# A change to a kernel

A Trainium2 kernel in Tile. Each change is traced through the code before it is run; then its result is given, and at the end why.

## The inputs

From the reference program:

~~~python
D_MODEL = 1024
BATCH = 1
SEQ = 512
DEPTH = 2
N_MIXERS = 2
N_GLA_LAYERS = (DEPTH + 1) // 2
N_ATTN_LAYERS = DEPTH // 2
GRID_W = 64
GLA_HEADS = 4
GLA_KEY_DIM = D_MODEL // 2
GLA_VAL_DIM = D_MODEL
GLA_DK = GLA_KEY_DIM // GLA_HEADS
GLA_DV = GLA_VAL_DIM // GLA_HEADS
GLA_GATE_RANK = 16
GLA_GATE_NORMALIZER = 16.0
GLA_CHUNK = 64
GLA_IN_DIM = 2 * GLA_KEY_DIM + 2 * GLA_VAL_DIM + 2 * GLA_GATE_RANK
ATTN_HEAD_DIM = 128
ATTN_Q_HEADS = D_MODEL // ATTN_HEAD_DIM
ATTN_KV_HEADS = 2
ATTN_GROUP = ATTN_Q_HEADS // ATTN_KV_HEADS
ATTN_QKV_DIM = (ATTN_Q_HEADS + 2 * ATTN_KV_HEADS) * ATTN_HEAD_DIM
QUERY_BLOCK = 128
ROPE_THETA = 10000.0
ROPE_PAIRS_PER_AXIS = ATTN_HEAD_DIM // 4
D_FF = 2816
CONV_WIDTH = 3
NORM_EPS = 1e-6
kernel_name = 'hybrid_gla_gqa2drope_convffn_encoder'
_drawn_inputs = setup_inputs
def setup_inputs(seed: int = 0) -> dict:
    key = jax.random.key(seed)
    ks = jax.random.split(key, 20)
    nrm = lambda k, shape, s: jax.random.normal(k, shape, jnp.float32) * s
    NG, NA = N_GLA_LAYERS, N_ATTN_LAYERS
    return {
        'x': nrm(ks[0], (BATCH, SEQ, D_MODEL), 1.0),
        'norm_mix': 1.0 + nrm(ks[1], (DEPTH, D_MODEL), 0.01),
        'norm_ffn': 1.0 + nrm(ks[2], (DEPTH, D_MODEL), 0.01),
        'gla_w_in': nrm(ks[3], (NG, D_MODEL, GLA_IN_DIM), D_MODEL ** -0.5),
        'gla_w_gate_up_f': nrm(ks[4], (NG, GLA_GATE_RANK, GLA_KEY_DIM), GLA_GATE_RANK ** -0.5),
        'gla_b_gate_f': nrm(ks[5], (NG, GLA_KEY_DIM), 0.1),
        'gla_w_gate_up_b': nrm(ks[6], (NG, GLA_GATE_RANK, GLA_KEY_DIM), GLA_GATE_RANK ** -0.5),
        'gla_b_gate_b': nrm(ks[7], (NG, GLA_KEY_DIM), 0.1),
        'gla_norm': 1.0 + nrm(ks[8], (NG, GLA_DV), 0.01),
        'gla_w_out': nrm(ks[9], (NG, GLA_VAL_DIM, D_MODEL), GLA_VAL_DIM ** -0.5),
        'attn_w_qkv': nrm(ks[10], (NA, D_MODEL, ATTN_QKV_DIM), D_MODEL ** -0.5),
        'attn_q_norm': 1.0 + nrm(ks[11], (NA, ATTN_HEAD_DIM), 0.01),
        'attn_k_norm': 1.0 + nrm(ks[12], (NA, ATTN_HEAD_DIM), 0.01),
        'attn_w_out': nrm(ks[13], (NA, ATTN_Q_HEADS * ATTN_HEAD_DIM, D_MODEL),
                          (ATTN_Q_HEADS * ATTN_HEAD_DIM) ** -0.5),
        'ffn_w_up': nrm(ks[14], (DEPTH, D_MODEL, 2 * D_FF), D_MODEL ** -0.5),
        'ffn_w_conv': nrm(ks[15], (DEPTH, CONV_WIDTH, 2 * D_FF), CONV_WIDTH ** -0.5),
        'ffn_b_conv': nrm(ks[16], (DEPTH, 2 * D_FF), 0.01),
        'ffn_w_down': nrm(ks[17], (DEPTH, D_FF, D_MODEL), D_FF ** -0.5),
    }
def setup_inputs(seed=0):
    import zlib
    import numpy as np
    out = dict(_drawn_inputs(seed))
    spreads = {}
    factors = {'norm_mix': 4.313,
     'norm_ffn': 5.795,
     'gla_b_gate_f': 2.853,
     'gla_b_gate_b': 2.903,
     'gla_norm': 8.0,
     'attn_q_norm': 38.552,
     'attn_k_norm': 45.035,
     'ffn_b_conv': 16.48}
    for name, (base, spread) in spreads.items():
        noise = np.random.default_rng([zlib.crc32(name.encode()), seed]).standard_normal(out[name].shape)
        drawn = base * np.exp(spread * noise) if base else spread * noise
        out[name] = __import__('jax').numpy.asarray(drawn.astype(out[name].dtype))
    for name, factor in factors.items():
        out[name] = (out[name] * factor).astype(out[name].dtype)
    return out
~~~

## The kernel

This version passes the check below. Parts that the changes do not touch are left out, as marked.

~~~python
import collections
from contextlib import ExitStack
import concourse.bass as bass
from concourse import mybir
from concourse._compat import with_exitstack
from concourse.masks import make_identity, make_lower_triangular
F32 = mybir.dt.float32
F32R = mybir.dt.float32r
U8 = mybir.dt.uint8
AF = mybir.ActivationFunctionType
ALU = mybir.AluOpType
P = 128
S = 512
D = 1024
KC = D // P
NT = S // P
EPS = 1e-6
GH, DK, DV = 4, 128, 256
CHUNK = 64
QH, HD = 8, 128
DFF = 2816
FC = DFF // P
SEG_BANKS = (("acc", "acc", "pt", "pt"), ("s", "s", "acc", "acc"), ("acc", "pt", "pt", "s"), ("s", "acc", "acc", "acc"))
GATE_STEPS, GATE_LAG = (0, 2, 5, 7, 10, 12, 15, 17), 2
LAGS = (4, 6)
Q_STEPS = {1: (0, (4,) * 4), 2: (4, (3, 3, 2, 2, 2, 2, 2)), 3: (11, (2,) * 8)}
Q_READY = {1: (4, (3, 3, 2, 1, 1, 0, 1)), 2: (11, (3, 2, 2, 1, 1, 1, 0, 1)), 3: (19, (3, 2, 2, 1, 1, 1, 0, 1))}
O_STEPS = (22, 23, 25, 27, 29, 31, 32, 33, 34, 35, 36, 37)
PC_NORM = 0
PC_BG = PC_NORM + 32
PC_QK = PC_BG + 8
PC_N = PC_QK + 4
@with_exitstack
def hybrid_encoder_kernel(
    ctx: ExitStack,
# ... lines 36 to 42 left out
    scan_mask: bass.AP,
    w_vg: bass.AP,
    w_r: bass.AP,
    w_kq: bass.AP,
# ... lines 47 to 53 left out
):
    nc = tc.nc
    pe, act, dve, pool, sync = nc.tensor, nc.scalar, nc.vector, nc.gpsimd, nc.sync
    mm = pe.matmul
    cp = ctx.enter_context(tc.tile_pool(name="cp", bufs=1))
    sp = ctx.enter_context(tc.tile_pool(name="sp", bufs=1))
    pp = ctx.enter_context(tc.tile_pool(name="pp", bufs=1, space=bass.MemoryType.PSUM))
    uid = [0]
    def nm(s):
        uid[0] += 1
        return f"{s}{uid[0]}"
    PS = {"acc": 3, "s": 2, "pt": 2, "po": 1}
    def bank(tag, n):
        return pp.tile([P, S], F32, tag=tag, bufs=PS[tag], name=nm(n))
    def pair(tag, bufs, dt, n):
        return sp.tile([P, 2 * S], dt, tag=tag, bufs=bufs, name=nm(n))
    def big(dt, n):
        return pair("g", 22, dt, n)
    def tmp(tag, n, w=S):
        return sp.tile([P, w], F32, tag=tag, bufs={"u": 4, "t": 6, "sq": 3}[tag], name=nm(n))
    def tiny(w, n, tag="tiny"):
        return sp.tile([P, 8], F32, tag=tag, bufs={"tiny": 36, "tiny2": 4}[tag], name=nm(n))[:, :w]
    x = [cp.tile([P, S], F32, name=f"x{c}") for c in range(KC)]
    prm = cp.tile([P, PC_N], F32, name="prm")
    class Weights:
        def __init__(self):
            self.todo, self.made, self.raw, self.by_dma, self.pending = [], {}, {}, [], []
        def add(self, src):
            for i in range(src.shape[0]):
                self.todo += [(src, i, 0), (src, i, 1)]
        def make(self, key):
            src, i, h = key
            if h == 0 and (id(src), i) not in self.raw:
                t = sp.tile([P, 4 * S], F32, tag="raw", bufs=2, name=nm("raw"))
                sync.dma_start(t, src[i])
                self.raw[id(src), i] = t
            r = self.raw[id(src), i][:, h * 2 * S : (h + 1) * 2 * S]
            hi, lo = pair("wh", 3, F32R, "wh"), pair("wl", 3, F32R, "wl")
            if any(src is a and i < n for a, n in self.by_dma):
                act.activation(hi, r, AF.Copy)
                act.activation(lo, r, AF.Copy, scale=-1.0)
                self.pending.append((lo, r))
            else:
                self.split(hi, lo, r, 2 if src is w_vg and i < 2 else 1, src is w_vg and i == 0 and h == 0)
            self.made[id(src), i, h] = (hi, lo)
        def flush(self):
            for lo, r in self.pending:
                pool.dma_start(lo.bitcast(F32), r, accum_op=ALU.add)
            self.pending = []
        def split(self, hi, lo, r, pieces, first):
            n = 2 * S // pieces
            for q in range(pieces):
                sl = slice(q * n, (q + 1) * n)
                if first and q == 0:
                    dve.tensor_copy(hi[:, sl], r[:, sl])
                else:
                    act.activation(hi[:, sl], r[:, sl], AF.Copy)
                dve.tensor_tensor(lo[:, sl], r[:, sl], hi[:, sl].bitcast(F32), ALU.subtract)
        def half(self, src, n):
            key = (id(src), n // 2, n % 2)
            self.flush()
            while key not in self.made:
                self.make(self.todo.pop(0))
            if self.todo:
                self.make(self.todo.pop(0))
            return self.made.pop(key)
    W = Weights()
    up = [w_up[i] for i in range(2)]
    down = [w_down[i] for i in range(2)]
    for a in (w_vg, w_kq, w_gout, up[0], down[0]):
        W.add(a)
    qk_order = [w_akq[i : i + 1] for i in range(w_akq.shape[0])]
    for a in qk_order[:2] + [w_av] + qk_order[2:] + [w_aout, up[1], down[1]]:
        W.add(a)
    W.by_dma += [(a, 1) for a in qk_order + [w_av]] + [(w_aout, 2)]
    act.dma_start(prm, par)
    raw = [sp.tile([P, 4 * S], F32, tag="raw", bufs=2, name=f"first{i}") for i in range(2)]
    for c in range(KC):
        sync.dma_start(x[c], xT[c * P : (c + 1) * P, :])
        r = slice((c % 4) * S, (c % 4 + 1) * S)
        sync.dma_start(raw[c // 4][:, r], w_vg[c // 4, :, r])
        W.raw[id(w_vg), c // 4] = raw[c // 4]
    eye = tmp("sq", "eye")[:, :P]
    make_identity(nc, eye)
    identr = cp.tile([P, P], F32R, name="ident")
    dve.tensor_copy(identr, eye)
    ident = identr.bitcast(F32)
    two = tmp("u", "two")
    dve.memset(two[:, :P], 2.0 ** -5)
    dve.memset(two[:, P : 2 * P], -(2.0 ** -6))
    warm = bank("po", "warm")
    for i in range(8):
        mm(warm[:, :P], two[:, :P], two[:, P : 2 * P], start=i == 0, stop=i == 7)
    halfneg = cp.tile([P, 8], F32, name="halfneg")
    dve.tensor_copy(halfneg, warm[:, :8])
    ones = cp.tile([P, 1], F32, name="ones")
    dve.memset(ones, 1.0 / D)
    bd = cp.tile([P, 2], F32, name="bd")
    dve.memset(bd, 0.0)
    dve.memset(bd[0:64, 0:1], 1.0 / HD)
    dve.memset(bd[64:128, 1:2], 1.0 / HD)
    def rsqrt_eps(src, w, n, scale=None, tag="tiny"):
        t = tiny(w, n, tag)
        if scale is None:
            dve.tensor_scalar(t, src, EPS, None, ALU.add)
        else:
            dve.tensor_scalar(t, src, scale, EPS, ALU.mult, ALU.add)
        r = tiny(w, n, tag)
        pool.tensor_tensor(r, t, halfneg[:, :w], ALU.pow)
        return r
    def bcast_rows(cols):
        ps = bank("po", "bc")
        for j in range(NT):
            pe.transpose(ps[:, j * P : (j + 1) * P], cols[j], ident)
        return ps
    class Norm:
        def __init__(self, idx):
            self.idx = idx
            self.ss = None
            self.hl = [None] * KC
            self.done = 0
        def chunk(self, c, late=False):
            self.high(c)
            self.low(c)
            if not late:
                self.square(c)
        def weight(self, c):
            return prm[:, PC_NORM + self.idx * KC + c : PC_NORM + self.idx * KC + c + 1]
        def high(self, c):
            t = pair("xhl", 8, F32R, "xhl")
            act.activation(t[:, :S], x[c], AF.Copy, scale=self.weight(c))
            self.hl[c] = (t[:, :S], t[:, S:])
        def low(self, c):
            hi, lo = self.hl[c]
            dve.scalar_tensor_tensor(lo, x[c], self.weight(c), hi.bitcast(F32), ALU.mult, ALU.subtract)
        def square(self, c):
            q = tmp("sq", "sq")
            act.activation(q, x[c], AF.Square)
            if self.ss is None:
                self.ss = q
            else:
                dve.tensor_tensor(self.ss, self.ss, q, ALU.add)
            self.done += 1
        def tokens(self):
            assert self.done == KC
            ps = bank("po", "ms")
            for j in range(NT):
                mm(ps[:, j : j + 1], self.ss[:, j * P : (j + 1) * P], ones, start=True, stop=True)
            self.ms = ps[:, :NT]
            r = rsqrt_eps(self.ms, NT, "rtok")
            self.rtok = cp.tile([P, NT], F32, name=nm("rtok"))
            dve.tensor_copy(self.rtok, r)
        def rows(self):
            b = bcast_rows([self.rtok[:, j : j + 1].to_broadcast([P, P]) for j in range(NT)])
            self.R = sp.tile([P, S], F32, tag="R", bufs=1, name=nm("R"))
            dve.tensor_copy(self.R, b)
    def mm3(ps, wh, wl, mh, ml, start, stop):
        mm(ps, wh, mh, start=start, stop=False)
        mm(ps, wh, ml, start=False, stop=False)
        mm(ps, wl, mh, start=False, stop=stop)
    def feature_steps(wh, wl, hl, ps):
        for k in range(KC):
            sl = slice(k * P, (k + 1) * P)
            mm3(ps, wh[:, sl], wl[:, sl], *hl[k], k == 0, k == KC - 1)
            if k == 2:
                W.flush()
            yield
    def feature_tile(*a):
        for _ in feature_steps(*a):
            pass
    def token_steps(src, i0, hl, ps, width, per_half):
        for hf in range(KC // per_half):
            wh, wl = W.half(src, i0 + hf)
# ... lines 227 to 239 left out
    def token_tiles(*a):
        for _ in token_steps(*a):
            pass
    def out_steps(src, hl, nxt):
        pss, ws = {}, {}
        def part(ng, ks):
            if ng not in pss:
                pss[ng] = [bank("s" if ng % 2 else "acc", "op") for _ in range(2)]
            for k in ks:
                hf, kk = divmod(k, 4)
                if (ng, hf) not in ws:
                    ws[ng, hf] = W.half(src, ng * 2 + hf)
                wh, wl = ws[ng, hf]
                for i, (wt, mv) in enumerate(((wh, hl[k][0]), (wh, hl[k][1]), (wl, hl[k][0]))):
                    for n in range(2):
                        sl = slice((kk * 2 + n) * P, (kk * 2 + n + 1) * P)
                        mm(pss[ng][n], wt[:, sl], mv, start=k == 0 and i == 0, stop=k == KC - 1 and i == 2)
                W.flush()
                yield
        def end(ng):
            for n in range(2):
                c = ng * 2 + n
                dve.tensor_tensor(x[c], x[c], pss[ng][n], ALU.add)
                nxt.chunk(c)
        yield from part(0, range(6))
        yield from part(1, range(6))
        for ng in range(2):
            yield from part(ng, (6, 7))
            end(ng)
        for ng in (2, 3):
            yield from part(ng, range(KC))
            end(ng)
    def gla(norm, nxt):
# ... lines 273 to 281 left out
        g = [big(F32, "g") for _ in range(NT)]
        def seg(i, between=None):
            ps = [bank(tag, "vg") for tag in SEG_BANKS[i]]
            for n, _ in enumerate(token_steps(w_vg, i * 4, norm.hl, ps, S, 2)):
                if between is not None:
                    between(n)
            return ps
        def seg_out(ps, dst, h):
            for j in range(NT):
                o = dst[j][:, h * S : (h + 1) * S]
                r = norm.rtok[:, j : j + 1]
                dve.tensor_scalar(o, ps[j], r, None, ALU.mult)
        ps = seg(0)
# ... lines 295 to 300 left out
        smask = cp.tile([P, P], U8, name="smask")
# ... lines 302 to 304 left out
        cw = cp.tile([P, 2 * 2 * FC * 4], F32, name="cw")
        rraw = sp.tile([P, KC * 32], F32, tag="sq", bufs=3, name="rraw")
# ... lines 307 to 309 left out
        rw4 = rw.rearrange("p (k o c) -> p k o c", k=KC, o=4)
        act.activation(rw4[:, :, 0:3, :], rv.to_broadcast([P, KC, 3, 32]), AF.Copy)
        dve.tensor_tensor(rw4[:, :, 3:4, :], rv, rw4[:, :, 0:1, :].bitcast(F32), ALU.subtract)
        graw = sp.tile([P, 4 * S], F32, tag="raw", bufs=2, name="graw")
        for i in range(4):
            sync.dma_start(graw[i * 32 : (i + 1) * 32, : 2 * S], w_gate)
        gst = big(F32R, "gst")
        act.activation(gst, graw[:, : 2 * S], AF.Copy)
        pool.tensor_tensor(gst[64:96, :], graw[64:96, : 2 * S], gst[64:96, :].bitcast(F32), ALU.subtract)
        rp = bank("acc", "rp")
        for k in range(KC):
            for i in range(2):
                mm(rp, rw[:, k * P : (k + 1) * P], norm.hl[k][i], start=k == 0 and i == 0, stop=k == KC - 1 and i == 1)
        norm.rows()
        rf = tmp("u", "rf")
        dve.tensor_tensor(rf, rp, norm.R, ALU.mult)
        rst = sp.tile([P, S], F32R, tag="u", bufs=4, name="rst")
        act.activation(rst, rf, AF.Copy)
        dve.tensor_tensor(rst[32:64, :], rf[32:64, :], rst[32:64, :].bitcast(F32), ALU.subtract)
        EK, FK = {}, {}
        act.preload_act_table_set("natural_log_exp_and_others")
        def gate(n):
            h, d = divmod(n, 2)
            z = bank("po", "z")
            col = (d * GH + h) * P
            mm(z, gst[:, col : col + P], rst, start=True, stop=True)
            b = prm[:, PC_BG + d * GH + h : PC_BG + d * GH + h + 1]
            a = tmp("u", "ga")
            act.activation(a, z, AF.Abs, bias=b)
            m = tmp("u", "gm")
            dve.tensor_scalar(m, z, b, 0.0, ALU.add, ALU.min)
            act.activation(a, a, AF.Exp, scale=-1.0)
            act.activation(a, a, AF.Ln, bias=1.0)
            pool.tensor_tensor(m, m, a, ALU.subtract)
# ... lines 344 to 364 left out
        gates = [gate(n) for n in range(2 * GH)]
        def beside(n):
            for lag in (GATE_LAG, 0):
                if n - lag in GATE_STEPS:
                    next(gates[GATE_STEPS.index(n - lag)], None)
# ... lines 370 to 412 left out
            def upper():
                dve.copy_predicated(at3, msk, banks[1].rearrange("p (s c) -> p s c", c=P))
# ... lines 415 to 460 left out
        def tail(h):
            for c in (2 * h, 2 * h + 1):
                tp = bank("pt", "tp")
                for s in range(NT):
                    pe.transpose(tp[:, s * P : (s + 1) * P], g[s][:, c * P : (c + 1) * P], ident)
                t = pair("xhl", 8, F32R, "oT")
                act.activation(t[:, :S], tp, AF.Copy)
                dve.tensor_tensor(t[:, S:], tp, t[:, :S].bitcast(F32), ALU.subtract)
                oh[c] = (t[:, :S], t[:, S:])
        kqt = proj(0)
        for j in range(NT):
            act.activation(g[j], g[j], AF.Silu)
            pool.tensor_tensor(g[j].rearrange("p (h c) -> p h c", c=DV), g[j].rearrange("p (h c) -> p h c", c=DV),
                               gnw.rearrange("p (o c) -> p o c", o=1).to_broadcast([P, GH, DV]), ALU.mult)
        for h in range(GH):
            nxtk = proj(h + 1) if h + 1 < GH else None
            core(h, kqt, (lambda: tail(h - 1)) if h else None)
            kqt = nxtk
        sync.dma_start(cw, conv)
        osteps = out_steps(w_gout, oh, nxt)
        for _ in range(12):
            next(osteps)
        tail(GH - 1)
        for _ in osteps:
            pass
        return cw
    def ffn(layer, norm, cw, nxt):
        hl = []
        for m in range(FC):
            res, pss = [], []
            for t in range(2):
                ps = bank("s" if t else "acc", "up")
                feature_tile(*W.half(up[layer], 2 * m + t), norm.hl, ps)
                pss.append(ps)
                if m == 0 and t == 0:
                    norm.tokens()
                elif m == 0:
                    norm.rows()
            for t in range(2):
                ps = pss[t]
                cc = ((layer * 2 + t) * FC + m) * 4
                w = lambda i: cw[:, cc + i : cc + i + 1]
                u = tmp("u", "u")
                dve.tensor_tensor(u, ps, norm.R, ALU.mult)
                y = tmp("t", "y")
                act.activation(y, u, AF.Identity, scale=w(1), bias=w(3))
                dve.scalar_tensor_tensor(y[:, 1:], u[:, : S - 1], w(0), y[:, 1:], ALU.mult, ALU.add)
                dve.scalar_tensor_tensor(y[:, : S - 1], u[:, 1:], w(2), y[:, : S - 1], ALU.mult, ALU.add)
                res.append(y)
            act.activation(res[1], res[1], AF.Silu)
            dve.tensor_tensor(res[0], res[0], res[1], ALU.mult)
            t = big(F32R, "gu")
            act.activation(t[:, :S], res[0], AF.Copy)
            dve.tensor_tensor(t[:, S:], res[0], t[:, :S].bitcast(F32), ALU.subtract)
            hl.append((t[:, :S], t[:, S:]))
        cur, last = None, []
        for c in range(KC):
            ps = bank("acc", "dn")
            for k in range(FC):
                u = c * FC + k
                if u % 8 == 0:
                    cur = W.half(down[layer], u // 8)
                sl = slice((u % 8) * P, (u % 8 + 1) * P)
                if nxt is None and c == KC - 1 and k >= FC - 2:
                    last.append((cur[0][:, sl], cur[1][:, sl], *hl[k]))
                    continue
                mm3(ps, cur[0][:, sl], cur[1][:, sl], *hl[k], k == 0, k == FC - 1)
            for cols in (slice(0, S // 2), slice(S // 2, S)):
                for i, (wh, wl, mh, ml) in enumerate(last):
                    mm3(ps[:, cols], wh, wl, mh[:, cols], ml[:, cols], False, cols.stop == S and i == len(last) - 1)
            if nxt is not None or c < KC - 1:
                dve.tensor_tensor(x[c], x[c], ps, ALU.add)
                if nxt is not None:
                    nxt.chunk(c)
                else:
                    sync.dma_start(out[c * P : (c + 1) * P, :], x[c])
            else:
                for sl, queue in ((slice(0, S // 2), sync), (slice(S // 2, S), act)):
                    dve.tensor_tensor(x[c][:, sl], x[c][:, sl], ps[:, sl], ALU.add)
                    queue.dma_start(out[c * P : (c + 1) * P, sl], x[c][:, sl])
    def attention(norm, nxt):
        act.preload_act_table_set("natural_log_exp_and_others")
        cs = big(F32, "rope")
        sync.dma_start(cs, rope)
        cos, sin = cs[:, :S], cs[:, S:]
        eps = cp.tile([P, 2 * NT], F32, name="eps")
        eps = {1.0: eps[:, :NT], float(HD): eps[:, NT:]}
        by_block = lambda a: a.rearrange("p (j o) -> p j o", o=1).to_broadcast([P, NT, 2])
        by_two = lambda a: a.rearrange("p (j e) -> p j e", e=2)
        def scale_tok(sq, by, keep):
            ps = bank("pt", "hs")
            for j in range(NT):
                mm(ps[:, 2 * j : 2 * j + 2], sq[:, j * P : (j + 1) * P], bd, start=True, stop=True)
            t = tiny(8, "hs", "tiny2")
            dve.scalar_tensor_tensor(by_two(t), by_two(ps[:, :8]), by, by_block(eps[by]), ALU.mult, ALU.add)
            o = cp.tile([P, 8], F32, name=nm(keep))
            pool.tensor_tensor(o, t, halfneg, ALU.pow)
            return o
        def roped(i, wcol, by, keep, tag="acc"):
# ... lines 560 to 570 left out
            def turned(n):
                dst, src, w, tab = rt[n]
                dve.scalar_tensor_tensor(dst, src, w, tab, ALU.mult, ALU.mult)
# ... lines 574 to 587 left out
            def head(e):
                r = slice(64 * e, 64 * e + 64)
                sub.tensor_tensor(res[e][0:64, :], t[0][r, :], t[1][r, :], ALU.subtract)
                pool.tensor_tensor(res[e][64:128, :], t[2][r, :], t[3][r, :], ALU.add)
                return res[e]
            return head, sc
        def split(y, tile_):
            act.activation(tile_[:, :S], y, AF.Copy)
            dve.tensor_tensor(tile_[:, S:], y, tile_[:, :S].bitcast(F32), ALU.subtract)
        def whole(gen):
            while True:
                try:
                    next(gen)
                except StopIteration as e:
                    return e.value
# ... lines 603 to 616 left out
        def qpair(i, tag="acc"):
            head, sc = yield from roped(1 + i, PC_QK, float(HD), "qsc", tag)
            for e in range(2):
                y = head(e)
                yield
                t = big(F32R, "q")
                split(y, t)
                heads[2 * i + e] = (t, sc, e)
                yield
        def run(gen, n):
            for _ in range(n):
                next(gen)
# ... lines 629 to 638 left out
        kk = whole(kg)
        run(qg, 2)
        ps = [bank("acc" if j < 2 else "pt", "av") for j in range(NT)]
# ... lines 642 to 656 left out
        def scores(h, j):
            qt, sc, e = heads[h]
            kt = kk[h // 4]
            js = slice(j * P, (j + 1) * P)
            s = bank("s", "s")
            mm3(s, qt[:, js], qt[:, S + j * P : S + (j + 1) * P], kt[:, :S], kt[:, S:], True, True)
            scj = sc[:, 2 * j + e : 2 * j + e + 1]
            mx, nb, sm, rc = (tiny(1, n) for n in ("mx", "nb", "sm", "rc"))
            dve.reduce_max(mx, s, axis=mybir.AxisListType.X)
            dve.tensor_scalar(nb, mx, scj, -1.0, ALU.mult, ALU.mult)
            p = tmp("t", "p")
            act.activation(p, s, AF.Exp, scale=scj, bias=nb, accum_out=sm)
            probs[h, j] = (p, sm, rc)
        def shares(h, j):
            p, sm, rc = probs[h, j]
            dve.reciprocal(rc, sm)
            dve.tensor_scalar(p, p, rc, None, ALU.mult)
            probs[h, j] = p
        def copy(h, j):
            t = sp.tile([P, S], F32R, tag="t", bufs=6, name=nm("pr"))
            act.dma_start(t.bitcast(F32), probs[h, j])
            probs[h, j] = t
        def turn(h, j):
            hf, i = divmod(j, 2)
            if i == 0:
                pts[h, hf] = tuple(big(F32R, n).rearrange("p (k q) -> p k q", q=256) for n in ("pth", "ptl"))
            ph3, pl3 = pts[h, hf]
            p = probs.pop((h, j))
            tp = bank("pt", "pt")
            for k in range(NT):
                pe.transpose(tp[:, k * P : (k + 1) * P].bitcast(F32R), p[:, k * P : (k + 1) * P], identr)
            isl = slice(i * P, (i + 1) * P)
            tp3 = tp.rearrange("p (k q) -> p k q", q=P)
            act.activation(ph3[:, :, isl], tp3, AF.Copy)
            dve.tensor_tensor(pl3[:, :, isl], tp3, ph3[:, :, isl].bitcast(F32), ALU.subtract)
        def mix(h, hf):
            ph3, pl3 = pts.pop((h, hf))
            vo = (h // 4) * HD
            if hf == 0:
                pos[h] = bank("po", "po")
            dst = pos[h][:, hf * 256 : (hf + 1) * 256]
            for k in range(NT):
                vsl = slice(k * 256 + vo, k * 256 + vo + HD)
                mm3(dst, vh[:, vsl], vl[:, vsl], ph3[:, k, :], pl3[:, k, :], k == 0, k == NT - 1)
            if hf == 1:
                t = big(F32R, "oT") if h < 4 else pair("xhl", 8, F32R, "oT")
                split(pos[h], t)
                oh[h] = (t[:, :S], t[:, S:])
# ... lines 705 to 715 left out
        for t in range(len(blocks) + LAG2):
            if t < len(blocks):
                scores(*blocks[t])
            if 1 <= t <= len(blocks):
                copy(*blocks[t - 1])
            for g in plan[t]:
                next(g, None)
            if LAG <= t < len(blocks) + LAG:
                turn(*blocks[t - LAG])
            if t < len(blocks):
                shares(*blocks[t])
            if t >= LAG2:
                h, j = blocks[t - LAG2]
                if j % 2 == 1:
                    mix(h, j // 2)
        whole(osteps)
    norms = [Norm(i) for i in range(4)]
    cw = gla(norms[0], norms[1])
    ffn(0, norms[1], cw, norms[2])
    attention(norms[2], norms[3])
    ffn(1, norms[3], cw, None)
def _layout(inputs):
    import numpy as np
    i = {k: np.asarray(v) for k, v in inputs.items()}
    con = np.ascontiguousarray
    a = {}
    a["xT"] = con(i["x"][0].T)
    fm = lambda w: w.reshape(-1, P).T
    q, k = i["attn_q_norm"][0], i["attn_k_norm"][0]
    dup = lambda w: np.concatenate([w, w])[:, None]
    a["par"] = con(np.concatenate(
        [fm(i["norm_mix"][0]), fm(i["norm_ffn"][0]), fm(i["norm_mix"][1]), fm(i["norm_ffn"][1]),
         fm(i["gla_b_gate_f"][0]), fm(i["gla_b_gate_b"][0]),
         dup(q[:64]), dup(q[64:]), dup(k[:64]), dup(k[64:])], axis=1))
    cv = np.concatenate([i["ffn_w_conv"], i["ffn_b_conv"][:, None, :]], axis=1)
    a["conv"] = con(cv.reshape(2, 4, 2 * FC, P).transpose(3, 0, 2, 1).reshape(P, -1))
    a["gla_norm"] = con(np.broadcast_to(i["gla_norm"][0], (P, DV)))
    wg = np.zeros((32, 1024), np.float32)
    wg[:16, :512] = i["gla_w_gate_up_f"][0]
    wg[16:, 512:] = i["gla_w_gate_up_b"][0]
    a["w_gate"] = wg
    inv = (10000.0 ** (-np.arange(32) / 32)).astype(np.float32)
    row = np.repeat(np.arange(8, dtype=np.float32), 64)
    col = np.tile(np.arange(64, dtype=np.float32), 8)
    ang = np.concatenate([row[:, None] * inv, col[:, None] * inv], axis=1).T.astype(np.float64)
    ang = np.concatenate([ang, ang])
    a["rope"] = con(np.concatenate([np.cos(ang), np.sin(ang)], axis=1).astype(np.float32))
    sm = np.ones((P, S + 1), np.float32)
    sm[:, ::CHUNK] = 0.0
    a["scan_mask"] = sm
    w = i["gla_w_in"][0]
    ks = lambda m: m.reshape(m.shape[0] // P, P, -1)
    vg = ks(w[:, 1024:3072]).reshape(2, 4, P, 4, S)
    a["w_vg"] = con(vg.transpose(3, 0, 2, 1, 4).reshape(8, P, 4 * S))
    a["w_r"] = con(ks(w[:, 3072:]).transpose(1, 0, 2).reshape(P, KC * 32))
    qk = ks(w[:, :1024]).reshape(KC, P, 2, GH, P)[:, :, ::-1]
    a["w_kq"] = con(qk.transpose(3, 1, 2, 0, 4).reshape(GH, P, 4 * S))
    def outw(m):
        return con(ks(m).reshape(KC, P, 4, 2, P).transpose(2, 1, 0, 3, 4).reshape(4, P, 4 * S))
    a["w_gout"] = outw(i["gla_w_out"][0])
    w = i["attn_w_qkv"][0]
    def halves(m):
        n = m.shape[1] // 256
        t = m.reshape(KC, P, n, 2, 2, 64)
        return t.transpose(2, 1, 4, 0, 3, 5).reshape(n, P, 4 * S)
    a["w_akq"] = con(np.concatenate([halves(w[:, 1024:1280]), halves(w[:, :1024])]))
    a["w_av"] = con(ks(w[:, 1280:]).transpose(1, 0, 2).reshape(1, P, 4 * S))
    a["w_aout"] = outw(i["attn_w_out"][0])
    up = i["ffn_w_up"].reshape(2, KC, P, 2, FC, P)
    a["w_up"] = con(up.transpose(0, 4, 2, 3, 1, 5).reshape(2, FC, P, 4 * S))
    dn = i["ffn_w_down"].reshape(2, FC, P, KC, P)
    dn = dn.transpose(0, 3, 1, 2, 4).reshape(2, KC * FC // 16, 16, P, P)
    a["w_down"] = con(dn.transpose(0, 1, 3, 2, 4).reshape(2, -1, P, 4 * S))
    return a
def kernel(**inputs):
    import numpy as _np
    import concourse.bacc as _bacc
    import concourse.tile as _tile
    from concourse import mybir as _mybir
    from concourse.bass_utils import run_bass_kernel_spmd as _run
    nc = _bacc.Bacc("TRN2", target_bir_lowering=False, num_devices=1)
    arrays, args = {}, {}
    for name, a in _layout(inputs).items():
        arrays[f"in_{name}_dram"] = a
        args[name] = nc.dram_tensor(f"in_{name}_dram", a.shape, _mybir.dt.from_np(a.dtype), kind="ExternalInput").ap()
    args["out"] = nc.dram_tensor("out_0_dram", (D, S), _mybir.dt.from_np(_np.dtype("float32")), kind="ExternalOutput").ap()
    with _tile.TileContext(nc) as tc:
        hybrid_encoder_kernel(tc, **args)
    r = _run(nc, [arrays], core_ids=[0])
    return _np.ascontiguousarray(r.results[0]["out_0_dram"].T)[None]
~~~

## The check

Each version is built for the chip and then run in the instruction-level simulator with its race detector on. The run must end, and the outputs must be finite and agree with the reference within bounds. A version can fail by a data race, a semaphore race, a deadlock, NaN or inf, wrong values, a read of memory that it has not written, or a refusal by the build. The simulator fills memory that was never written with NaN and refuses most reads of bytes that still belong to an earlier tile. Tile gives a tile its slot at its first write; tiles of one tag take their slots in the order in which the code first writes them, while other ready work may be reordered; a deadlock over slots is found when the kernel is built.

## Change 1, to the kernel above

~~~diff
--- before.py
+++ after.py
@@ -1,4 +1,5 @@
 import collections
+import contextlib
 from contextlib import ExitStack
 import concourse.bass as bass
 from concourse import mybir
@@ -26,6 +27,10 @@
 Q_STEPS = {1: (0, (4,) * 4), 2: (4, (3, 3, 2, 2, 2, 2, 2)), 3: (11, (2,) * 8)}
 Q_READY = {1: (4, (3, 3, 2, 1, 1, 0, 1)), 2: (11, (3, 2, 2, 1, 1, 1, 0, 1)), 3: (19, (3, 2, 2, 1, 1, 1, 0, 1))}
 O_STEPS = (22, 23, 25, 27, 29, 31, 32, 33, 34, 35, 36, 37)
+PLAIN = 4
+PARTS = (4, 4, 4, 4, 3, 3)
+TILES = {4: (2, 2, 2, 2), 3: (3, 3, 2)}
+AHEAD = 4
 PC_NORM = 0
 PC_BG = PC_NORM + 32
 PC_QK = PC_BG + 8
@@ -69,36 +74,87 @@
         return sp.tile([P, 2 * S], dt, tag=tag, bufs=bufs, name=nm(n))
     def big(dt, n):
         return pair("g", 22, dt, n)
-    def tmp(tag, n, w=S):
-        return sp.tile([P, w], F32, tag=tag, bufs={"u": 4, "t": 6, "sq": 3}[tag], name=nm(n))
+    stage = []
+    def tmp(tag, n, w=S, dt=F32):
+        pool_ = sp if tag == "sq" else stage[-1]
+        return pool_.tile([P, w], dt, tag=tag, bufs={"u": 4, "t": 6, "sq": 3}[tag], name=nm(n))
     def tiny(w, n, tag="tiny"):
         return sp.tile([P, 8], F32, tag=tag, bufs={"tiny": 36, "tiny2": 4}[tag], name=nm(n))[:, :w]
     x = [cp.tile([P, S], F32, name=f"x{c}") for c in range(KC)]
     prm = cp.tile([P, PC_N], F32, name="prm")
     class Weights:
         def __init__(self):
-            self.todo, self.made, self.raw, self.by_dma, self.pending = [], {}, {}, [], []
+            self.todo, self.made, self.raw, self.sums, self.by_dma, self.pending = [], {}, {}, {}, [], []
+            self.ahead = 1
         def add(self, src):
             for i in range(src.shape[0]):
                 self.todo += [(src, i, 0), (src, i, 1)]
         def make(self, key):
+            if isinstance(key[0], str):
+                getattr(self, key[0])(key)
+                return
             src, i, h = key
+            alone = any(src is a for a in down)
+            if alone:
+                first = src is down[0] and False
+                t = pair("xhl", 8, F32, "draw") if (i, h) != (0, 0) else big(F32, "draw")
+                sync.dma_start(t, src[i][:, h * 2 * S : (h + 1) * 2 * S])
+                self.convert(key, t, (i, h) == (0, 0), True)
+                return
             if h == 0 and (id(src), i) not in self.raw:
                 t = sp.tile([P, 4 * S], F32, tag="raw", bufs=2, name=nm("raw"))
                 sync.dma_start(t, src[i])
                 self.raw[id(src), i] = t
             r = self.raw[id(src), i][:, h * 2 * S : (h + 1) * 2 * S]
-            hi, lo = pair("wh", 3, F32R, "wh"), pair("wl", 3, F32R, "wl")
             if any(src is a and i < n for a, n in self.by_dma):
-                act.activation(hi, r, AF.Copy)
+                self.convert(key, r, False, True)
+            else:
+                hi, lo = pair("wh", 3, F32R, "wh"), pair("wl", 3, F32R, "wl")
+                self.split(hi, lo, r, 2 if src is w_vg and i < 2 else 1, src is w_vg and i == 0 and h == 0)
+                self.made[id(src), i, h] = (hi, lo)
+        def convert(self, key, r, spare, by_dma):
+            n = r.shape[1]
+            if spare:
+                hi, lo = (pair("xhl", 8, F32R, n_)[:, :n] for n_ in ("xwh", "xwl"))
+            else:
+                hi, lo = pair("wh", 3, F32R, "wh")[:, :n], pair("wl", 3, F32R, "wl")[:, :n]
+            act.activation(hi, r, AF.Copy)
+            if by_dma:
                 act.activation(lo, r, AF.Copy, scale=-1.0)
-                self.pending.append((lo, r))
+                self.pending.append((lo.bitcast(F32), r))
             else:
-                self.split(hi, lo, r, 2 if src is w_vg and i < 2 else 1, src is w_vg and i == 0 and h == 0)
-            self.made[id(src), i, h] = (hi, lo)
+                dve.tensor_tensor(lo, r, hi.bitcast(F32), ALU.subtract)
+            self.made[(id(key[0]),) + key[1:] if not isinstance(key[0], str) else key] = (hi, lo)
+        def load(self, key):
+            _, layer, m = key
+            src = up[layer][m]
+            r = sp.tile([P, 4 * S], F32, tag="raw", bufs=2, name=nm("raw"))
+            e = big(F32, "sum") if m <= PLAIN + 1 else pair("xhl", 8, F32, "sum")
+            sync.dma_start(r, src)
+            sync.dma_start(e[:, :S], src[:, 2 * S : 3 * S])
+            self.pending.append((e[:, :S], src[:, 3 * S :]))
+            self.pending.append((r[:, 2 * S : 3 * S], src[:, :S]))
+            self.raw[layer, m], self.sums[layer, m] = r, e
+        def rowA1(self, key):
+            _, layer, m = key
+            self.convert(key, self.raw[layer, m][:, : 2 * S], m > PLAIN, False)
+        def sum12(self, key):
+            _, layer, m = key
+            r, e = self.raw[layer, m], self.sums[layer, m]
+            dve.tensor_tensor(e[:, S:], e[:, :S], r[:, :S], ALU.add)
+            self.convert(key, e, m > PLAIN, False)
+        def sum43(self, key):
+            _, layer, m = key
+            r, e = self.raw[layer, m], self.sums[layer, m]
+            dve.tensor_tensor(r[:, S : 2 * S], r[:, S : 2 * S], e[:, S:], ALU.add)
+            self.convert(key, r[:, S : 3 * S], False, False)
+        def oneA22(self, key):
+            _, layer, m = key
+            self.convert(key, self.raw.pop((layer, m))[:, 3 * S :], m == PLAIN, False)
+            del self.sums[layer, m]
         def flush(self):
-            for lo, r in self.pending:
-                pool.dma_start(lo.bitcast(F32), r, accum_op=ALU.add)
+            for dst, src in self.pending:
+                pool.dma_start(dst, src, accum_op=ALU.add)
             self.pending = []
         def split(self, hi, lo, r, pieces, first):
             n = 2 * S // pieces
@@ -110,22 +166,51 @@
                     act.activation(hi[:, sl], r[:, sl], AF.Copy)
                 dve.tensor_tensor(lo[:, sl], r[:, sl], hi[:, sl].bitcast(F32), ALU.subtract)
         def half(self, src, n):
-            key = (id(src), n // 2, n % 2)
+            return self.get((id(src), n // 2, n % 2))
+        def get(self, key):
             self.flush()
             while key not in self.made:
                 self.make(self.todo.pop(0))
-            if self.todo:
-                self.make(self.todo.pop(0))
+            for _ in range(self.ahead):
+                if self.todo:
+                    self.make(self.todo.pop(0))
             return self.made.pop(key)
     W = Weights()
     up = [w_up[i] for i in range(2)]
     down = [w_down[i] for i in range(2)]
-    for a in (w_vg, w_kq, w_gout, up[0], down[0]):
+    def part_tiles(p):
+        first = KC * sum(PARTS[:p])
+        return [(c, range(first + c * PARTS[p], first + (c + 1) * PARTS[p])) for c in range(KC)]
+    def part_keys(layer, tiles):
+        return [(down[layer], u // 16, u // 8 % 2) for _, us in tiles for u in us if u % 8 == 0]
+    def schedule():
+        beside, m = {}, 0
+        for p, n in enumerate(PARTS):
+            tiles = part_tiles(p - 1) if p else []
+            for share in TILES[n]:
+                beside[m], tiles, m = tiles[:share], tiles[share:], m + 1
+        return beside
+    BESIDE = schedule()
+    def add_ffn(layer):
+        for m in range(PLAIN):
+            if m == PLAIN - 1:
+                W.todo.append(("load", layer, PLAIN))
+            W.todo += [(up[layer], m, 0), (up[layer], m, 1)]
+        for m in range(PLAIN, FC):
+            if m + 1 < FC:
+                W.todo.append(("load", layer, m + 1))
+            W.todo += [(n, layer, m) for n in ("rowA1", "sum12", "sum43")]
+            W.todo += part_keys(layer, BESIDE[m])
+            W.todo.append(("oneA22", layer, m))
+        W.todo += part_keys(layer, part_tiles(len(PARTS) - 1))
+    for a in (w_vg, w_kq, w_gout):
         W.add(a)
+    add_ffn(0)
     qk_order = [w_akq[i : i + 1] for i in range(w_akq.shape[0])]
-    for a in qk_order[:2] + [w_av] + qk_order[2:] + [w_aout, up[1], down[1]]:
+    for a in qk_order[:2] + [w_av] + qk_order[2:] + [w_aout]:
         W.add(a)
-    W.by_dma += [(a, 1) for a in qk_order + [w_av]] + [(w_aout, 2)]
+    add_ffn(1)
+    W.by_dma += [(a, 1) for a in qk_order + [w_av]] + [(w_aout, 2)] + [(a, PLAIN) for a in up]
     act.dma_start(prm, par)
     raw = [sp.tile([P, 4 * S], F32, tag="raw", bufs=2, name=f"first{i}") for i in range(2)]
     for c in range(KC):
@@ -138,7 +223,7 @@
     identr = cp.tile([P, P], F32R, name="ident")
     dve.tensor_copy(identr, eye)
     ident = identr.bitcast(F32)
-    two = tmp("u", "two")
+    two = tmp("sq", "two")
     dve.memset(two[:, :P], 2.0 ** -5)
     dve.memset(two[:, P : 2 * P], -(2.0 ** -6))
     warm = bank("po", "warm")
@@ -323,7 +408,7 @@
         norm.rows()
         rf = tmp("u", "rf")
         dve.tensor_tensor(rf, rp, norm.R, ALU.mult)
-        rst = sp.tile([P, S], F32R, tag="u", bufs=4, name="rst")
+        rst = tmp("u", "rst", dt=F32R)
         act.activation(rst, rf, AF.Copy)
         dve.tensor_tensor(rst[32:64, :], rf[32:64, :], rst[32:64, :].bitcast(F32), ALU.subtract)
         EK, FK = {}, {}
@@ -477,6 +562,10 @@
             core(h, kqt, (lambda: tail(h - 1)) if h else None)
             kqt = nxtk
         sync.dma_start(cw, conv)
+        taps = cw.rearrange("p (l t m w) -> p l t m w", l=2, t=2, m=FC)
+        for l in range(2):
+            v_ = taps[:, l, 1, PLAIN:, 0:3]
+            dve.tensor_scalar(v_, v_, -1.0, None, ALU.mult)
         osteps = out_steps(w_gout, oh, nxt)
         for _ in range(12):
             next(osteps)
@@ -485,59 +574,167 @@
             pass
         return cw
     def ffn(layer, norm, cw, nxt):
-        hl = []
-        for m in range(FC):
-            res, pss = [], []
+        H = S // 2
+        wide = lambda n: stage[-1].tile([P, 2 * S], F32, tag="w4", bufs=4, name=nm(n))
+        hl, forms = [], {}
+        def build():
+            hs = []
+            for i in range(4):
+                t = big(F32, "h")
+                for e in range(2):
+                    c = 2 * i + e
+                    dve.scalar_tensor_tensor(t[:, e * S : (e + 1) * S], x[c], norm.weight(c), norm.R,
+                                             ALU.mult, ALU.mult)
+                    yield
+                hs.append(t.rearrange("p (c s) -> p c s", s=S))
+            q2 = (slice(0, 2), slice(2, 4))
+            blk = lambda i, j: [hs[2 * i + q][:, :, j * H : (j + 1) * H] for q in range(2)]
+            b11, b12, b21, b22 = blk(0, 0), blk(0, 1), blk(1, 0), blk(1, 1)
+            v4 = lambda t: t.rearrange("p (k s) -> p k s", s=H)
+            def pieces(name, srcs):
+                hi, lo = v4(big(F32R, "th")), v4(big(F32R, "tl"))
+                n = 4 // len(srcs)
+                for q, src in enumerate(srcs):
+                    sl = slice(q * n, (q + 1) * n)
+                    act.activation(hi[:, sl], src, AF.Copy)
+                    dve.tensor_tensor(lo[:, sl], src, hi[:, sl].bitcast(F32), ALU.subtract)
+                forms[name] = (hi, lo)
+            def combine(eng, dst, a, b, op):
+                for q in range(2):
+                    eng.tensor_tensor(dst[:, q2[q]], a[q], b[q], op)
+            halves = lambda t: [t[:, q] for q in q2]
+            pieces("B11", b11)
+            yield
+            t1, t2, t3 = (v4(big(F32, "ts")) for _ in range(3))
+            combine(dve, t1, b11, b12, ALU.subtract)
+            yield
+            combine(dve, t2, b22, halves(t1), ALU.add)
+            yield
+            pieces("T2", [t2])
+            yield
+            pieces("T1", [t1])
+            yield
+            combine(pool, t3, b22, b12, ALU.subtract)
+            combine(pool, t2, halves(t2), b21, ALU.subtract)
+            yield
+            pieces("B21", b21)
+            yield
+            pieces("B22", b22)
+            yield
+            pieces("T3", [t3])
+            yield
+            pieces("T4", [t2])
+            yield
+        building = build()
+        def gated(m, u):
+            y = wide("y")
+            for t in range(2):
+                cc = ((layer * 2 + t) * FC + m) * 4
+                w = lambda i: cw[:, cc + i : cc + i + 1]
+                ut, yt = u[:, t * S : (t + 1) * S], y[:, t * S : (t + 1) * S]
+                act.activation(yt, ut, AF.Identity, scale=w(1), bias=w(3))
+                dve.scalar_tensor_tensor(yt[:, 1:], ut[:, : S - 1], w(0), yt[:, 1:], ALU.mult, ALU.add)
+                dve.scalar_tensor_tensor(yt[:, : S - 1], ut[:, 1:], w(2), yt[:, : S - 1], ALU.mult, ALU.add)
+            act.activation(y[:, S:], y[:, S:], AF.Silu)
+            dve.tensor_tensor(y[:, :S], y[:, :S], y[:, S:], ALU.mult)
+            t = big(F32R, "gu")
+            act.activation(t[:, :S], y[:, :S], AF.Copy)
+            dve.tensor_tensor(t[:, S:], y[:, :S], t[:, :S].bitcast(F32), ALU.subtract)
+            hl.append((t[:, :S], t[:, S:]))
+        def plain(m):
+            u = wide("u")
             for t in range(2):
                 ps = bank("s" if t else "acc", "up")
                 feature_tile(*W.half(up[layer], 2 * m + t), norm.hl, ps)
-                pss.append(ps)
                 if m == 0 and t == 0:
                     norm.tokens()
                 elif m == 0:
                     norm.rows()
-            for t in range(2):
-                ps = pss[t]
-                cc = ((layer * 2 + t) * FC + m) * 4
-                w = lambda i: cw[:, cc + i : cc + i + 1]
-                u = tmp("u", "u")
-                dve.tensor_tensor(u, ps, norm.R, ALU.mult)
-                y = tmp("t", "y")
-                act.activation(y, u, AF.Identity, scale=w(1), bias=w(3))
-                dve.scalar_tensor_tensor(y[:, 1:], u[:, : S - 1], w(0), y[:, 1:], ALU.mult, ALU.add)
-                dve.scalar_tensor_tensor(y[:, : S - 1], u[:, 1:], w(2), y[:, : S - 1], ALU.mult, ALU.add)
-                res.append(y)
-            act.activation(res[1], res[1], AF.Silu)
-            dve.tensor_tensor(res[0], res[0], res[1], ALU.mult)
-            t = big(F32R, "gu")
-            act.activation(t[:, :S], res[0], AF.Copy)
-            dve.tensor_tensor(t[:, S:], res[0], t[:, :S].bitcast(F32), ALU.subtract)
-            hl.append((t[:, :S], t[:, S:]))
-        cur, last = None, []
-        for c in range(KC):
+                else:
+                    for _ in range(4 if m < PLAIN - 1 else 8):
+                        next(building, None)
+                if m == 0 and t == 1:
+                    dve.tensor_tensor(u[:, :S], first, norm.R, ALU.mult)
+                    dve.tensor_tensor(u[:, S:], ps, norm.R, ALU.mult)
+                elif m > 0:
+                    dve.tensor_tensor(u[:, t * S : (t + 1) * S], ps, norm.R, ALU.mult)
+                first = ps
+            gated(m, u)
+        def product(dst, pair_, at, form, start, stop):
+            hi, lo = forms[form]
+            for kk in range(4):
+                sl = slice((at + kk) * P, (at + kk + 1) * P)
+                for i, (w, b) in enumerate(((pair_[0], hi), (pair_[0], lo), (pair_[1], hi))):
+                    mm(dst, w[:, sl], b[:, kk], start=start and kk == 0 and i == 0,
+                       stop=stop and kk == 3 and i == 2, skip_group_check=True)
+        cur = [None]
+        def down_tile(p, c, us, last):
             ps = bank("acc", "dn")
-            for k in range(FC):
-                u = c * FC + k
+            k0 = sum(PARTS[:p])
+            late = []
+            for i, u in enumerate(us):
                 if u % 8 == 0:
-                    cur = W.half(down[layer], u // 8)
+                    cur[0] = W.half(down[layer], u // 8)
                 sl = slice((u % 8) * P, (u % 8 + 1) * P)
-                if nxt is None and c == KC - 1 and k >= FC - 2:
-                    last.append((cur[0][:, sl], cur[1][:, sl], *hl[k]))
+                if last and nxt is None and c == KC - 1 and i >= len(us) - 2:
+                    late.append((cur[0][0][:, sl], cur[0][1][:, sl], *hl[k0 + i]))
                     continue
-                mm3(ps, cur[0][:, sl], cur[1][:, sl], *hl[k], k == 0, k == FC - 1)
-            for cols in (slice(0, S // 2), slice(S // 2, S)):
-                for i, (wh, wl, mh, ml) in enumerate(last):
-                    mm3(ps[:, cols], wh, wl, mh[:, cols], ml[:, cols], False, cols.stop == S and i == len(last) - 1)
-            if nxt is not None or c < KC - 1:
-                dve.tensor_tensor(x[c], x[c], ps, ALU.add)
-                if nxt is not None:
-                    nxt.chunk(c)
-                else:
-                    sync.dma_start(out[c * P : (c + 1) * P, :], x[c])
-            else:
-                for sl, queue in ((slice(0, S // 2), sync), (slice(S // 2, S), act)):
+                mm3(ps, cur[0][0][:, sl], cur[0][1][:, sl], *hl[k0 + i], i == 0, i == len(us) - 1)
+            for cols in (slice(0, H), slice(H, S)):
+                for i, (wh, wl, mh, ml) in enumerate(late):
+                    mm3(ps[:, cols], wh, wl, mh[:, cols], ml[:, cols], False, cols.stop == S and i == len(late) - 1)
+            if late:
+                for sl, queue in ((slice(0, H), sync), (slice(H, S), act)):
                     dve.tensor_tensor(x[c][:, sl], x[c][:, sl], ps[:, sl], ALU.add)
                     queue.dma_start(out[c * P : (c + 1) * P, sl], x[c][:, sl])
+                return
+            dve.tensor_tensor(x[c], x[c], ps, ALU.add)
+            if last and nxt is not None:
+                nxt.chunk(c)
+            elif last:
+                sync.dma_start(out[c * P : (c + 1) * P, :], x[c])
+        def seven(m, part):
+            X = bank("s", "X")
+            a1 = W.get(("rowA1", layer, m))
+            product(X[:, :H], a1, 0, "B11", True, False)
+            s12 = W.get(("sum12", layer, m))
+            product(X[:, H:], s12, 4, "T2", False, True)
+            v = stage[-1].tile([P, H], F32, tag="v", bufs=2, name=nm("v"))
+            act.activation(v, X[:, :H], AF.Copy)
+            dve.tensor_tensor(v, v, X[:, H:], ALU.subtract)
+            Y = bank("pt", "Y")
+            product(Y[:, :H], s12, 0, "T1", True, False)
+            s43 = W.get(("sum43", layer, m))
+            product(Y[:, H:], s43, 4, "T3", False, False)
+            u = wide("u")
+            dve.tensor_tensor(u[:, 3 * H :], v, Y[:, :H], ALU.add)
+            dve.tensor_tensor(u[:, 3 * H :], u[:, 3 * H :], Y[:, H:], ALU.add)
+            for c, us in BESIDE[m]:
+                down_tile(part - 1, c, us, False)
+            product(X[:, :H], a1, 4, "B21", False, True)
+            act.activation(u[:, :H], X[:, :H], AF.Copy)
+            a22 = W.get(("oneA22", layer, m))
+            product(Y[:, H:], a22, 0, "T4", False, True)
+            product(Y[:, :H], s43, 0, "B22", False, True)
+            dve.tensor_tensor(u[:, H : 3 * H].rearrange("p (t s) -> p t s", s=H),
+                              v.rearrange("p (t s) -> p t s", t=1).to_broadcast([P, 2, H]),
+                              Y.rearrange("p (t s) -> p t s", s=H), ALU.add)
+            gated(m, u)
+        m = 0
+        for part, n in enumerate(PARTS):
+            for _ in range(n):
+                if m < PLAIN:
+                    plain(m)
+                    if m == PLAIN - 1:
+                        for _ in building:
+                            pass
+                        W.ahead = AHEAD
+                else:
+                    seven(m, part)
+                m += 1
+        for c, us in part_tiles(len(PARTS) - 1):
+            down_tile(len(PARTS) - 1, c, us, True)
+        W.ahead = 1
     def attention(norm, nxt):
         act.preload_act_table_set("natural_log_exp_and_others")
         cs = big(F32, "rope")
@@ -673,7 +870,7 @@
             dve.tensor_scalar(p, p, rc, None, ALU.mult)
             probs[h, j] = p
         def copy(h, j):
-            t = sp.tile([P, S], F32R, tag="t", bufs=6, name=nm("pr"))
+            t = tmp("t", "pr", dt=F32R)
             act.dma_start(t.bitcast(F32), probs[h, j])
             probs[h, j] = t
         def turn(h, j):
@@ -730,10 +927,20 @@
                     mix(h, j // 2)
         whole(osteps)
     norms = [Norm(i) for i in range(4)]
-    cw = gla(norms[0], norms[1])
-    ffn(0, norms[1], cw, norms[2])
-    attention(norms[2], norms[3])
-    ffn(1, norms[3], cw, None)
+    @contextlib.contextmanager
+    def staged(name):
+        with tc.tile_pool(name=name, bufs=1) as p:
+            stage.append(p)
+            yield
+            stage.pop()
+    with staged("gla"):
+        cw = gla(norms[0], norms[1])
+    with staged("ffn0"):
+        ffn(0, norms[1], cw, norms[2])
+    with staged("att"):
+        attention(norms[2], norms[3])
+    with staged("ffn1"):
+        ffn(1, norms[3], cw, None)
 def _layout(inputs):
     import numpy as np
     i = {k: np.asarray(v) for k, v in inputs.items()}
~~~

### Trace

1. Hunks in order.
- New import and constants `PLAIN = 4`, `PARTS`, `TILES`, `AHEAD = 4`.
- `tmp` takes tags `u` and `t` from a per-stage pool.
- `Weights` gains `convert`, `load`, `rowA1`, `sum12`, `sum43`, `oneA22` (tags `raw` 2, `wh`/`wl` 3, `xhl` 8, `g` 22). `flush` takes (dst, src). `get` makes `self.ahead` items per call.
- `part_tiles`, `BESIDE`, `add_ffn` reorder `W.todo`; `up[:PLAIN]` joins `by_dma`.
- `two` moves to `sq`; `rst` goes through `tmp`.
- Gate taps in `cw` are negated for m ≥ 4.
- `ffn` is rewritten: `build`, `gated`, `plain`, `product`, `down_tile`, `seven` (banks `s`, `pt`, `acc`; tags `w4` 4, `v` 2).
- `pr` goes through `tmp`; four staged pools. `_layout` is unchanged.

2. Space. A stage could hold `u` 4×2048 + `t` 6×2048 = 20480 bytes per partition, which is what left `sp`. The ffn stage holds `w4` 4×4096 + `v` 2×1024 = 18432 bytes. No stage exceeds what was removed. The full total cannot be formed, because `core`, `gate`, `kpair`, `proj`, `roped` and `token_steps` are partly left out.

3. Are the new operands legal? Each VectorE op in `seven` has one PSUM input (`v, v, X[:, H:]`; `v, Y[:, :H]`). The `pool` combines use SBUF tiles only. Accumulating DMAs are issued from `pool`, the queue that the Trainium skill, "DMA: Bandwidth & Descriptors", requires for accumulation. `X[:, :H]` opens with start True, and `X[:, H:]` follows without it. The Trainium skill, "PSUM — Partial Sum Buffer", says the first flag clears the bits of the whole bank, so the second half overwrites and the later `B21` product adds onto columns 0–255. `Y` behaves the same way.

4. Is the seven-product algebra right? Raw columns are A11, A12, A21, A22 in steps of S. `e` = (A21+A22, A21+A22+A11); `s43` = (A12+A11+A21+A22, A21+A11). v = A11·B11 − (A11+A21+A22)·T2.
- v + (A21+A22)·T1 + s43[0]·B22 = A11·B12 + A12·B22.
- v + (A21+A22)·T1 + (A21+A11)·T3 = −(A21·B12 + A22·B22).
- v + (A21+A11)·T3 + A22·T4 = −(A21·B11 + A22·B21).
The negated taps `taps[:, l, 1, PLAIN:, 0:3]` undo the sign on the gate half and leave the bias alone. The algebra holds.

5. Does `down_tile` index the weights as they are laid out? `_layout` orders blocks u = c·22 + k. `part_tiles(0)` gives c = 1 the blocks 4..7 and pairs them with `hl[0..3]`. Block 4 is (c = 0, k = 4), while (c = 1, k = 0) is block 22. Only c = 0 of part 0 matches. Any run that gets this far produces finite wrong values.

6. Is `lo` complete before its first read in `plain(3)`? The todo order is …(up,2,1), `load` 4, (up,3,0). The look-ahead of get (2,1) is spent on `load` 4, so (up,3,0) is made in the `while` loop, after `self.flush()`. `lo` then holds −r until `W.flush()` at `k == 2`. The matmuls `mm(ps, wl, mh, ...)` for k = 0, 1, 2 are traced before that accumulate and read the uncorrected `lo`. This is a second source of wrong values.

7. Does `sum12` see the pending accumulates of its `load`? Between `load` m+1 and `sum12` m+1 lie at least six items, more than one `get` makes, so a `flush` falls between them. Items 4 and 5 are flushed by the gets that follow their loads, or before them at `k == 2`. Ordered.

8. How far does `get` run ahead once `W.ahead = AHEAD`? The loop `for _ in range(self.ahead): if self.todo: self.make(self.todo.pop(0))` runs on every call and has no bound on distance: one key is consumed, four are made.
- Items left after `plain(3)`: layer 0 has 72 products + 16 loads + 22 down halves = 110; attention has 10 + 2 + 8 = 20; layer 1 has 8 + 2 + 110 = 120. Total 250.
- The first get makes 5 items, so after g gets 1 + 4g are made.
- `seven(m)` calls `get` five times for m = 4..15 (four products, one down half), so `seven(9)` covers gets 26–30.
- Layer 0's list is finished at get 28, and the attention weights at get 33. `load` (1,4), item 137, is made at get 34 in `seven(10)`.
- Item 250 is made at get 63. `seven(16)` has two down halves and covers gets 61–66.
All weights of attention and of layer 1 are therefore traced inside `ffn(0, ...)`, before its last `down_tile` loop.

9. What does that do to tag `xhl`? Layer 1 makes there: `xwh`/`xwl` for down (0,0) and `oneA22` 4, then four tiles per m for `rowA1` and `sum12` at m = 5..21, plus the `sum` and `draw` tiles. The last reads of the 72 `xwh`/`xwl` tiles are by matmuls in `ffn(1, ...)`. After all of them in code order comes `nxt.chunk(c)` in the final `down_tile`, whose `high` writes `pair("xhl", 8, F32R, "xhl")` for `norms[2]`. Tiles of one tag are first written in code order, so `norms[2].hl[0]` waits behind those 72 tiles. Eight slots hold at most eight of them, and none is released before layer 1 runs. Layer 1 needs x after attention, attention needs `norms[2].hl`, and the cycle closes. Reordering other work cannot break it, since it lies in tag order and data dependence alone.

10. The cycle has a second path. `rowA1` (1,5) writes `xwh` from `raw[1,5]`. That raw tile follows the attention raw tiles on a tag with two slots. Those drain only through `wh`/`wl` (three slots), which attention's matmuls release, and those matmuls read `norm.hl` of `norms[2]`. The dependence is the same.

11. Tag `g` on its own. Fourteen form tiles stay live. `sum` (1,4), `sum` (1,5) and `draw` (1,0,0) take three more slots early, leaving five for `gu`. A down part needs four, so reordering could still make progress. This tag is tight but does not decide the outcome.

12. Remaining places. `build` is exhausted before `seven(4)`, so it reads `x[c]` before any `down_tile` adds to it. `first` is assigned at t = 0 before its use at t = 1. `eye` and `two` use two of the three `sq` slots. `cw` is negated after its DMA and before `gated` reads it.

13. Weighing. The slot cycle of steps 8–10 is certain on every schedule and is found when the kernel is built, before anything is simulated. The wrong down-weight order (step 5) and the early read of `lo` (step 6) would show as wrong values only in a run that never starts. A space refusal is not indicated by step 2. The forecast is a deadlock over `xhl` slots, reported at build time.

Verdict before the run: it deadlocks (chance of passing: 1 in 100).

### Result

The version deadlocked.

~~~text
DeadlockException: Deadlock detected!
Tile wh696_3552 (needed by I-3554, InstActivation from kernel.py::121) is waiting for a slot of tag 'wh' of pool 'sp' (bufs=3); all of that tag's slots are held by wh687_3518, wh689_3522, wh692_3528.
Tile wl697_3553 (needed by I-3555, InstActivation from kernel.py::123) is waiting for a slot of tag 'wl' of pool 'sp' (bufs=3); all of that tag's slots are held by wl688_3519, wl690_3523, wl693_3529.
Tile raw703_3566 (needed by I-3567, InstDMACopy from kernel.py::106) is waiting for a slot of tag 'raw' of pool 'sp' (bufs=2); all of that tag's slots are held by raw691_3526, raw698_3556.
If the tiles on a line above must be live at the same time, raise bufs= for their tag or give some of them another tag.
  line 1009, in kernel: with _tile.TileContext(nc) as tc:
~~~

## Trying a fix

Steps 8 and 10: `wh687`, `wh689` and `wh692` are attention halves made inside `ffn(0, ...)`; `wh696` waits, holding `raw691`, so `raw703` waits too. Lookahead needs a distance bound in `get`, which also cures step 6. Step 5 needs part order in `_layout`.

~~~diff
--- before.py
+++ after.py
@@ -172,7 +172,6 @@
             while key not in self.made:
                 self.make(self.todo.pop(0))
-            for _ in range(self.ahead):
-                if self.todo:
-                    self.make(self.todo.pop(0))
+            while self.todo and list(self.made).index(key) + self.ahead >= len(self.made):
+                self.make(self.todo.pop(0))
             return self.made.pop(key)
     W = Weights()
@@ -992,5 +991,6 @@
     a["w_up"] = con(up.transpose(0, 4, 2, 3, 1, 5).reshape(2, FC, P, 4 * S))
     dn = i["ffn_w_down"].reshape(2, FC, P, KC, P)
-    dn = dn.transpose(0, 3, 1, 2, 4).reshape(2, KC * FC // 16, 16, P, P)
+    dn = np.split(dn.transpose(0, 3, 1, 2, 4), np.cumsum(PARTS)[:-1], axis=2)
+    dn = np.concatenate([d.reshape(2, -1, P, P) for d in dn], axis=1).reshape(2, KC * FC // 16, 16, P, P)
     a["w_down"] = con(dn.transpose(0, 1, 3, 2, 4).reshape(2, -1, P, 4 * S))
     return a
~~~

At most four keys are made beyond the one fetched, so no layer 1 `xhl` tile precedes `norms[2].hl`. A `load` adds no key, so the next half is still made one `get` early and flushed before its reads. Each `seven` needs all three `wh` slots, and `g` can reach 21 or 22 tiles. Four attention halves wait across the stage boundary on left-out code. These tight counts and the rounding of the seven products remain the risks. Chance of passing: 72 in 100.

The patched version passed the check.

The pass confirms that `get` bounded to four keys past the one fetched, with the part-ordered `_layout`, clears the build and the value check; neither hunk ran alone, nor the patched version on a chip. The bound cures the fault and gives up only look-ahead past four keys. The unused `first = src is down[0] and False` remains to be tidied.

The forecast's "Each `seven` needs all three `wh` slots" is false: in code order three must be live at once only in `seven(16)`, `seven(19)` and `seven(20)`, where a down half is carried past `oneA22` beside `sum43`. The names in the message bear out the try's reading. Get 28, for `sum43` in `seven(9)`, makes the first three attention halves; `u` and the bank `dn` take the next two numbers, 694 and 695; get 29 then makes `wh696`, and its fourth item makes `raw703`. Left-out lines can only shift all these numbers together.

## Why change 1 failed

Look-ahead must be bounded in distance, not only in items per call. By the check's rule, tiles of one tag are first written in code order, so a tile traced too early can stand before the tile that its own stage waits on. One item per call kept that distance fixed before the change.

Two further faults stood behind the build error. A weight stored in blocks must be laid out in the order in which the blocks are consumed, or be indexed as it is laid out; the old single loop over `c` and `k` matched `_layout`. An accumulating DMA must be traced before the reads of its result: the extra item made per `get` was always the next half, until a `load` took its turn.

On a chip. The build stops while the instructions are being ordered, so no program exists and nothing reaches a chip.

The trace in hindsight. Step 8 decided it; its counts (110, 250, gets 28, 34, 63) hold. Step 10 is the path that the message shows.

Step 13's "deadlock over `xhl` slots" does not match the report: the reported tags are `wh`, `wl` and `raw`, with `xhl` entering through write order. Step 5's "Only c = 0 of part 0 matches" is false: c = 7 of part 5 (blocks 173 to 175) also matches.

The patched version has neither second fault. For step 6, its `get` makes (up,3,0) a call early, because `load` adds nothing to `made`. Their effect on values was never run. The pass supports steps 3 and 4. Step 2 rested on left-out lines.

To carry over. When a prefetch depth is raised, count items made against items consumed per call. If the distance grows, find the first tiles of a later stage that fill a tag's slots, and check whether their readers wait, by data or tag order, on tiles traced after them.
